# A change to a kernel

A Trainium2 kernel in raw Bass for eight cores. Each change is traced through the code before it is run; then its result is given, and at the end why.

## The reference

~~~python
import math
import jax, jax.numpy as jnp
from jax import lax
import numpy as np
D_MODEL = 2048
BATCH = 8
SEQ = 2048
DEPTH = 1
HEAD_DIM = 64
MIX_WIDTH = D_MODEL
DIFF_WIDTH = MIX_WIDTH // 2
DIFF_HEADS = DIFF_WIDTH // (2 * HEAD_DIM)
SWA_WIDTH = MIX_WIDTH - DIFF_WIDTH
SWA_Q_HEADS = SWA_WIDTH // HEAD_DIM
SWA_KV_HEADS = SWA_Q_HEADS // 4
SWA_GROUP = SWA_Q_HEADS // SWA_KV_HEADS
WINDOW = 128
Q_BLOCK = 128
D_FF = -(-8 * D_MODEL // (3 * 256)) * 256
RMS_EPS = 1e-5
DIFF_Q_COLS = DIFF_HEADS * 2 * HEAD_DIM
DIFF_K_COLS = DIFF_HEADS * 2 * HEAD_DIM
DIFF_V_COLS = DIFF_HEADS * 2 * HEAD_DIM
SWA_Q_COLS = SWA_Q_HEADS * HEAD_DIM
SWA_K_COLS = SWA_KV_HEADS * HEAD_DIM
SWA_V_COLS = SWA_KV_HEADS * HEAD_DIM
IN_COLS = DIFF_Q_COLS + DIFF_K_COLS + DIFF_V_COLS + SWA_Q_COLS + SWA_K_COLS + SWA_V_COLS
def alibi_slopes(n_heads):
    return np.array([2.0 ** (-8.0 * (h + 1) / n_heads) for h in range(n_heads)], dtype=np.float32)
def lambda_init_fn(layer_idx):
    return 0.8 - 0.6 * math.exp(-0.3 * layer_idx)
def rmsnorm(x, w):
    xf = x.astype(jnp.float32)
    y = xf * lax.rsqrt(jnp.mean(xf * xf, axis=-1, keepdims=True) + RMS_EPS)
    return (y * w.astype(jnp.float32)).astype(x.dtype)
def diff_attention(q, k, v, lq1, lk1, lq2, lk2, subln_w, lambda_init):
    B, S = q.shape[0], q.shape[1]
    nblk = S // Q_BLOCK
    lam = (jnp.exp(jnp.sum(lq1.astype(jnp.float32) * lk1.astype(jnp.float32)))
           - jnp.exp(jnp.sum(lq2.astype(jnp.float32) * lk2.astype(jnp.float32)))
           + lambda_init)
    slopes = jnp.asarray(alibi_slopes(DIFF_HEADS))
    scale = HEAD_DIM ** -0.5
    kpos = jnp.arange(S)
    qb = q.reshape(B, nblk, Q_BLOCK, DIFF_HEADS, 2, HEAD_DIM).transpose(1, 0, 2, 3, 4, 5)
    def one_block(args):
        qblk, n = args
        qpos = n * Q_BLOCK + jnp.arange(Q_BLOCK)
        s = jnp.einsum('bqhcd,bkhcd->bhcqk', qblk, k).astype(jnp.float32) * scale
        dist = (qpos[:, None] - kpos[None, :]).astype(jnp.float32)
        s = s - slopes[None, :, None, None, None] * dist
        s = jnp.where(dist >= 0, s, -jnp.inf)
        p = jax.nn.softmax(s, axis=-1)
        a = p[:, :, 0] - lam * p[:, :, 1]
        return jnp.einsum('bhqk,bkhe->bqhe', a.astype(v.dtype), v)
    o = lax.map(one_block, (qb, jnp.arange(nblk)))
    o = o.transpose(1, 0, 2, 3, 4).reshape(B, S, DIFF_HEADS, 2 * HEAD_DIM)
    o = rmsnorm(o, subln_w) * (1.0 - lambda_init)
    return o.reshape(B, S, DIFF_HEADS * 2 * HEAD_DIM)
def swa_sink_attention(q, k, v, sinks):
    B, S = q.shape[0], q.shape[1]
    nblk = S // WINDOW
    scale = HEAD_DIM ** -0.5
    qb = q.reshape(B, nblk, WINDOW, SWA_KV_HEADS, SWA_GROUP, HEAD_DIM)
    def band(t):
        tp = jnp.pad(t, ((0, 0), (WINDOW, 0), (0, 0), (0, 0)))
        tb = tp.reshape(B, nblk + 1, WINDOW, SWA_KV_HEADS, HEAD_DIM)
        return jnp.concatenate([tb[:, :-1], tb[:, 1:]], axis=2)
    kb, vb = band(k), band(v)
    s = jnp.einsum('bnqhgd,bnkhd->bnhgqk', qb, kb).astype(jnp.float32) * scale
    i = jnp.arange(WINDOW)[:, None]
    j = jnp.arange(2 * WINDOW)[None, :]
    dist = WINDOW + i - j
    blk = jnp.arange(nblk)[:, None, None]
    valid = (dist >= 0) & (dist < WINDOW) & (blk * WINDOW - WINDOW + j >= 0)
    slopes = jnp.asarray(alibi_slopes(SWA_Q_HEADS)).reshape(SWA_KV_HEADS, SWA_GROUP)
    s = s - slopes[:, :, None, None] * dist.astype(jnp.float32)
    s = jnp.where(valid[None, :, None, None], s, -jnp.inf)
    sink = jnp.broadcast_to(
        sinks.astype(jnp.float32).reshape(SWA_KV_HEADS, SWA_GROUP)[None, None, :, :, None, None],
        s.shape[:-1] + (1,))
    p = jax.nn.softmax(jnp.concatenate([s, sink], axis=-1), axis=-1)[..., :-1]
    o = jnp.einsum('bnhgqk,bnkhd->bnqhgd', p.astype(v.dtype), vb)
    return o.reshape(B, S, SWA_Q_HEADS * HEAD_DIM)
def setup_inputs(seed: int = 0) -> dict:
    key = jax.random.key(seed)
    ks = jax.random.split(key, 16)
    f32 = jnp.float32
    nrm = lambda k, shape, s: jax.random.normal(k, shape, f32) * s
    return {
        "x": nrm(ks[0], (BATCH, SEQ, D_MODEL), 1.0),
        "attn_norm_w": 1.0 + nrm(ks[1], (DEPTH, D_MODEL), 0.02),
        "w_in": nrm(ks[2], (DEPTH, D_MODEL, IN_COLS), D_MODEL ** -0.5),
        "lambda_q1": nrm(ks[3], (DEPTH, HEAD_DIM), 0.1),
        "lambda_k1": nrm(ks[4], (DEPTH, HEAD_DIM), 0.1),
        "lambda_q2": nrm(ks[5], (DEPTH, HEAD_DIM), 0.1),
        "lambda_k2": nrm(ks[6], (DEPTH, HEAD_DIM), 0.1),
        "subln_w": 1.0 + nrm(ks[7], (DEPTH, 2 * HEAD_DIM), 0.02),
        "sinks": nrm(ks[8], (DEPTH, SWA_Q_HEADS), 0.5),
        "w_out": nrm(ks[9], (DEPTH, MIX_WIDTH, D_MODEL), MIX_WIDTH ** -0.5),
        "ffn_norm_w": 1.0 + nrm(ks[10], (DEPTH, D_MODEL), 0.02),
        "w_gate": nrm(ks[11], (DEPTH, D_MODEL, D_FF), D_MODEL ** -0.5),
        "w_up": nrm(ks[12], (DEPTH, D_MODEL, D_FF), D_MODEL ** -0.5),
        "w_down": nrm(ks[13], (DEPTH, D_FF, D_MODEL), D_FF ** -0.5),
        "final_norm_w": 1.0 + nrm(ks[14], (D_MODEL,), 0.02),
    }
def reference(x, attn_norm_w, w_in, lambda_q1, lambda_k1, lambda_q2, lambda_k2, subln_w,
              sinks, w_out, ffn_norm_w, w_gate, w_up, w_down, final_norm_w):
    B, S = x.shape[0], x.shape[1]
    splits = np.cumsum([DIFF_Q_COLS, DIFF_K_COLS, DIFF_V_COLS, SWA_Q_COLS, SWA_K_COLS]).tolist()
    for l in range(DEPTH):
        lambda_init = lambda_init_fn(l)
        h = rmsnorm(x, attn_norm_w[l])
        proj = jnp.einsum('bsd,dc->bsc', h, w_in[l])
        qa, ka, va, qs, ksw, vs = jnp.split(proj, splits, axis=-1)
        oa = diff_attention(
            qa.reshape(B, S, DIFF_HEADS, 2, HEAD_DIM),
            ka.reshape(B, S, DIFF_HEADS, 2, HEAD_DIM),
            va.reshape(B, S, DIFF_HEADS, 2 * HEAD_DIM),
            lambda_q1[l], lambda_k1[l], lambda_q2[l], lambda_k2[l], subln_w[l], lambda_init)
        ob = swa_sink_attention(
            qs.reshape(B, S, SWA_Q_HEADS, HEAD_DIM),
            ksw.reshape(B, S, SWA_KV_HEADS, HEAD_DIM),
            vs.reshape(B, S, SWA_KV_HEADS, HEAD_DIM),
            sinks[l])
        mixed = jnp.concatenate([oa, ob], axis=-1)
        x = x + jnp.einsum('bsc,cd->bsd', mixed, w_out[l])
        h = rmsnorm(x, ffn_norm_w[l])
        g = jnp.einsum('bsd,df->bsf', h, w_gate[l])
        u = jnp.einsum('bsd,df->bsf', h, w_up[l])
        x = x + jnp.einsum('bsf,fd->bsd', jax.nn.silu(g) * u, w_down[l])
    return rmsnorm(x, final_norm_w)
~~~

## The kernel

This version passes the check below. Parts that the changes do not touch are left out, as marked.

~~~python
import math
from dataclasses import dataclass, field
import numpy as np
import concourse.bass as bass
import concourse.mybir as mybir
from concourse.bass_utils import run_bass_kernel_spmd
F32 = mybir.dt.float32
BF16 = mybir.dt.bfloat16
AF = mybir.ActivationFunctionType
ALU = mybir.AluOpType
AX = mybir.AxisListType
S = 2048
D = 2048
NK = 16
GT = 512
EPS = 1e-5
LAMBDA_INIT = 0.8 - 0.6 * math.exp(-0.3 * 0)
SLOPE_D = [2.0 ** (-8.0 * (h + 1) / 8) for h in range(8)]
SLOPE_S = [2.0 ** (-8.0 * (h + 1) / 16) for h in range(16)]
NSLOT = 5
NOBF = 2
XAHEAD = 4
NPT = 4
LAG = 3
THIRDS = [(0, 15), (15, 30), (30, 44)]
SPANS = [(t, 0, GT) for _ in range(2) for t in range(4)] + [(0, 0, GT), (1, 0, GT), (2, 0, GT),
                                                           (3, 0, 256), (3, 256, 384), (3, 384, GT)]
NSPAN = len(SPANS)
UNITS = ([("d", h) for h in range(7, 1, -1)] + [("w", c, i) for c in range(2) for i in range(4)]
         + [("d", 1), ("d", 0)])
KBUF = [0, 1, 0, 1, 0, 1] + [0] * 4 + [1] * 4 + [0, 1]
VBUF = [0, 0, 1, 1, 0, 0] + [1] * 8 + [0, 0]
VSET = {4: 2, 6: 4, 14: 3}
def heads_of(u):
    return [u[1], u[1]] if u[0] == "d" else [8 * u[1] + u[2], 8 * u[1] + 4 + u[2]]
def chunk_of(u):
    return u[1] if u[0] == "d" else 8 + 4 * u[1] + u[2]
def qk_columns():
    cols = [np.arange(128) + h * 128 for h in range(8)]
    cols += [np.arange(128) + 1024 + h * 128 for h in range(8)]
    for c in range(2):
        for i in range(4):
            a, b = 8 * c + i, 8 * c + 4 + i
            cols.append(np.concatenate([np.arange(64) + 3072 + a * 64, np.arange(64) + 3072 + b * 64]))
    cols += [np.arange(128) + 4096 + c * 128 for c in range(2)]
    return cols
def v_columns():
    cols = [np.concatenate([np.arange(128) + 2048 + h * 128 for h in (a, a - 1)]) for a in (7, 5, 3, 1)]
    return cols + [np.arange(256) + 4352]
def out_rows():
    rows = [np.arange(1024)]
    for c in range(2):
        for i in range(4):
            for hd in (8 * c + i, 8 * c + 4 + i):
                rows.append(1024 + hd * 64 + np.arange(64))
    return np.concatenate(rows)
@dataclass
class Dense:
# ... lines 59 to 64 left out
    cost: float = 1.0
    first: bool = False
    k0: int = 0
    bank: int = 0
    cols: tuple = (0, GT)
    sid: int = -1
    seq: int = 0
@dataclass
class Item:
    job: int
    mms: list
    exps: list
    blocks: list
    masks: list
    first: bool = False
    last: bool = False
BIAS_G = [(h, dd) for h in range(7, 1, -1) for dd in range(-3, 13)]
BIAS_D = [(0, h, d) for h in (1, 0) for d in range(5)] + [(1, h, d) for h in range(16) for d in range(2)]
BIAS_AT = {("g",) + b: n for n, b in enumerate(BIAS_G)}
BIAS_AT.update({b: len(BIAS_G) + n for n, b in enumerate(BIAS_D)})
NBIAS = len(BIAS_AT)
def far(h, d):
    return d > 0 and SLOPE_D[h] * (128 * (d - 1) + 1) > 124.0
def items_of(u, g, job):
    T0 = 4 * g
    out = []
    if u[0] == "d" and u[1] >= 2:
        h = u[1]
        for kt in range(T0):
            nq = sum(not far(h, T0 + j - kt) for j in range(4))
            if nq:
                b = BIAS_AT["g", h, T0 - kt]
                out.append(Item(job, [(kt, 0, nq, 0)], [(0, nq * 128, (b, b))],
                                [(kt, q, q * 128) for q in range(nq)], []))
        b = [BIAS_AT["g", h, -j] for j in range(4)]
        out.append(Item(job, [(T0, 0, 4, 0)], [(0, 512, (b[0], b[0]))],
                        [(T0, q, q * 128) for q in range(4)], [(0, 1, "C")]))
        out.append(Item(job, [(T0 + 1, 1, 3, 0), (T0 + 3, 3, 1, 384)],
# ... lines 103 to 121 left out
class Plan:
    def __init__(self):
        self.steps = []
        self.groups = []
        self.items = []
        self.jobs = []
# ... lines 128 to 132 left out
        self.banks = list(range(8))
# ... lines 134 to 137 left out
    def step(self, *s):
        self.steps.append(s)
    def bank(self):
        b = self.banks[self.turn % len(self.banks)]
        self.turn += 1
        return b
    def piece(self, *p):
        self.pieces.append(p)
        self.piece_last.append(-1)
        r = len(self.pieces) - 1
        slot = r if r <= NSLOT else (r - 1) % NSLOT
        self.slot.append(slot)
        self.slot_turn.append(self.slot[:r].count(slot) + 1)
        return r
    def follower(self, r):
        return None if r == NSLOT else r + NSLOT + (1 if r < NSLOT else 0)
    def begin(self, grp):
        n = len(self.groups)
        self.groups.append(grp)
        grp.bank = self.bank()
        grp.first = any(self.piece_last[r] < 0 for r in grp.pieces)
        kind = {"o": "x2", "d": "x2"}.get(grp.kind, grp.kind)
        self.empty[kind] += 1
        grp.seq = self.empty[kind]
        for r in grp.pieces:
            self.piece_last[r] = n
        return n
    def projections(self, units):
        out = []
        for n in units:
            u = UNITS[n]
            first_of_c = u[0] == "w" and u[2] == 0
            qrow = u[1] if u[0] == "d" else 16 + 4 * u[1] + u[2]
            r = self.piece("wi", qrow)
            out += [Dense("q", qrow, tg, [r], n) for tg in range(4)]
            if u[0] == "d" or first_of_c:
                krow = 8 + u[1] if u[0] == "d" else 24 + u[1]
                r = self.piece("wi", krow)
                out += [Dense("k", krow, tg, [r], n) for tg in range(4)]
            if n in VSET:
                rs = [self.piece("wv", VSET[n], half) for half in range(2)]
                out += [Dense("v", VSET[n], tt, rs, n, count=32, cost=0.5) for tt in range(8)]
        return out
    def whole(self, grp, empty=True):
        n = self.begin(grp)
        self.step("mm", n, 0, grp.count)
        if empty:
            self.step("ev", n)
        self.release(n)
        return n
    def release(self, n):
        for r in self.groups[n].pieces:
            if r in self.final and self.final[r] == id(self.groups[n]):
                if self.follower(r) is not None:
                    self.step("ld", self.follower(r))
    def stretch(self, groups):
        assert not self.rest
        self.rest = groups
        for grp in groups:
            for r in grp.pieces:
                self.final[r] = id(grp)
    def fill(self, cost):
        self.owed += cost
        while self.rest and self.owed >= 0.5:
            grp = self.rest[0]
            if self.done == 0:
                self.current = self.begin(grp)
            k = min(grp.count - self.done, max(1, int(self.owed / grp.cost + 0.5)))
            self.step("mm", self.current, self.done, self.done + k)
            self.owed -= k * grp.cost
            self.done += k
            if self.done == grp.count:
                self.rest.pop(0)
                self.done = 0
                self.step("ev", self.current)
                self.release(self.current)
                self.after_group()
    def after_group(self):
        for f in self.hooks:
            f()
    def flush(self):
        self.fill(1e6)
        self.owed = 0.0
    def run_jobs(self, jobs, reserve):
        lists = []
        for (n, g) in jobs:
            j = len(self.jobs)
            its = items_of(UNITS[n], g, j)
            first = len(self.items) + sum(len(x) for x in lists)
            lists.append(its)
            self.jobs.append((n, g, first, first + len(its) - 1))
        total = sum(len(x) for x in lists)
        work = sum((grp.count - (self.done if i == 0 else 0)) * grp.cost for i, grp in enumerate(self.rest))
        each = max(0.0, work - reserve * len(jobs)) / total
        boundary = min(reserve, work / len(jobs))
        for its in lists:
            for it in its:
                self.items.append(it)
                i = len(self.items) - 1
                self.step("qk", i)
                if i >= 1 and self.items[i - 1].masks:
                    self.step("mk", i - 1)
                self.fill(each / 2)
                self.later()
                if i >= LAG:
                    self.pv(i - LAG, boundary)
                self.fill(each / 2)
                self.rest_of_output()
    def pv(self, i, boundary):
        if self.items[i].first:
            self.fill(boundary)
        self.step("pv", i)
        if self.items[i].last:
            j = self.items[i].job
            self.step("f1", j)
            self.half_done.append(j)
            self.due.append([1, j])
    def rest_of_output(self):
        while self.half_done:
            self.step("f1b", self.half_done.pop(0))
    def later(self):
        for d in list(self.due):
            d[0] -= 1
            if d[0] < 0:
                self.due.remove(d)
                self.step("f2", d[1])
                self.step("tr", d[1])
    def drain(self, last_masks=True):
        n = len(self.items)
        if self.items[n - 1].masks:
            self.step("mk", n - 1)
        for i in range(n - LAG, n):
            self.fill(3)
            self.later()
            self.pv(i, 6)
            self.fill(3)
            self.rest_of_output()
        for _ in range(3):
            self.fill(3)
            self.later()
    def build(self):
        self.final = {}
        self.owed = 0.0
        self.due = []
        self.hooks = []
        self.half_done = []
        self.opening()
        self.banks, self.turn = [0, 1], 0
        nu = len(UNITS)
        for s in range(nu - 2):
            self.stretch(self.projections([s + 1]))
            self.run_jobs([(s, g) for g in range(4)], 12 if UNITS[s][0] == "d" else 6)
            self.flush()
        p = self.projections([nu - 1])
        self.stretch([p[4 * (i % 2) + i // 2] for i in range(8)])
        kept = self.rest[-2:]
        self.rest = self.rest[:-2]
        self.run_jobs([(nu - 2, g) for g in range(4)] + [(nu - 1, 0), (nu - 1, 1)], 6)
        self.flush()
        self.rest = kept
        self.run_jobs([(nu - 1, 2)], 12)
        self.flush()
        self.outproj_a(nu)
        self.outproj_b()
        self.ffn(0)
        self.ffn(1)
    def opening(self):
        q, k = self.piece("wi", UNITS[0][1]), self.piece("wi", 8 + UNITS[0][1])
        v = [[self.piece("wv", a, half) for half in range(2)] for a in range(2)]
        for r in range(NSLOT + 1):
            self.step("ld", r)
        waiting = []
        for tg in range(4):
            gq, gk = Dense("q", UNITS[0][1], tg, [q]), Dense("k", 8 + UNITS[0][1], tg, [k])
            gv = [Dense("v", a, 2 * tg + i, v[a], 2 * a, count=32, cost=0.5) for a in range(2) for i in range(2)]
            if tg == 3:
                for grp in (gq, gk, gv[1], gv[3]):
                    for r in grp.pieces:
                        self.final[r] = id(grp)
            self.step("x", tg, 0)
            if tg:
                self.step("rb", tg - 1)
            for n in waiting[:2]:
                self.step("ev", n)
            self.step("x", tg, 1)
            for n in waiting[2:]:
                self.step("ev", n)
            waiting = [self.begin(gq), self.begin(gk)]
            for i in range(NK):
                for n in waiting:
                    self.step("mm", n, i, i + 1)
            for n in waiting:
                self.release(n)
            waiting.append(self.whole(gv[0], False))
            self.step("S", tg, self.bank())
            waiting.append(self.whole(gv[1], False))
            self.step("B", tg, self.bank())
            waiting += [self.whole(x, False) for x in gv[2:]]
        self.step("rb", 3)
        for n in waiting:
            self.step("ev", n)
    def outproj_a(self, nu):
        self.step("xa", 0)
        while self.due:
            self.later()
        for d in range(1, XAHEAD):
            self.step("xa", d)
        groups = []
        for d in range(NK):
            r = self.piece("wo", d)
            groups += [Dense("o", d, tg, [r], sid=4 + tg) for tg in range(2)]
        groups[1], groups[2] = groups[2], groups[1]
        for grp in groups:
            for r in grp.pieces:
                self.final[r] = id(grp)
        self.hooks = [self.square_last, self.next_x]
        self.sums = []
        self.rest = groups[:12]
        self.run_jobs([(nu - 1, 3)], 12)
        self.drain()
        self.flush()
        self.banks = list(range(8))
        self.step("wide")
        self.rest = groups[12:]
        for _ in range(3):
            self.fill(8)
            self.later()
        self.flush()
        self.step("xb")
        self.sums_out()
        self.hooks = []
        assert not self.due
    def next_x(self):
        grp = self.groups[-1]
        if grp.tg == 1 and grp.a + XAHEAD < NK:
            self.step("xa", grp.a + XAHEAD)
    def square_last(self):
        grp = self.groups[-1]
        self.step("sq", grp.sid, grp.a)
        self.sums_out()
        if grp.a:
            self.sums.append((grp.sid, grp.a))
    def sums_out(self):
        while self.sums:
            self.step("ac", *self.sums.pop(0))
    def outproj_b(self):
        groups = []
# ... lines 385 to 407 left out
        fo = [(8 + tg, d) for d in range(NK) for tg in (0, 1)] if half == 1 else []
        sid = 6 if half == 0 else 8
# ... lines 410 to 450 left out
    def last_third(self):
        for d in range(7, NK):
            self.step("lw", d)
        fo = []
        for sid in range(10, NSPAN):
            tg, c0, c1 = SPANS[sid]
            for d in range(NK):
                self.whole(Dense("d", d, tg, [], count=14, k0=2, cols=(c0, c1), sid=sid))
                self.square_last()
                if sid > 10 and d == 1:
                    self.step("S", sid - 1, self.bank())
                if sid > 10 and d == 3:
                    self.step("B", sid - 1, self.bank())
                    fo += [(sid - 1, x) for x in range(NK)]
                if fo:
                    self.step("fo", *fo.pop(0))
                if fo and sid >= 12:
                    self.step("fo", *fo.pop(0))
            self.sums_out()
        for f in fo:
            self.step("fo", *f)
        self.step("S", NSPAN - 1, self.bank())
        self.step("B", NSPAN - 1, self.bank())
        for d in range(NK):
            self.step("fo", NSPAN - 1, d)
def build_nc():
    nc = bass.Bass("TRN2", target_bir_lowering=False)
    PE, ACT, DVE, POOL, SP = nc.tensor, nc.scalar, nc.vector, nc.gpsimd, nc.sync
    plan = Plan()
    steps, groups, items, jobs, pieces = plan.steps, plan.groups, plan.items, plan.jobs, plan.pieces
    def din(name, shape):
        return nc.dram_tensor(name, shape, F32, kind="ExternalInput").ap()
    xT = din("xT", [D, S])
    wi = din("wi", [26, 128, 2048])
    wv = din("wv", [5, 2, 128, 2048])
    wo = din("wo", [16, 128, 2048])
    wg = din("wg", [44, 128, 2048])
    wu = din("wu", [44, 128, 2048])
    wd = din("wd", [16, 128, 44 * 128])
    params = din("params", [128, 448])
    out = nc.dram_tensor("out", [D, S], F32, kind="ExternalOutput").ap()
    x2s = nc.dram_tensor("x2s", [32, 128, GT], F32, kind="Internal").ap()
    xT_k = xT.rearrange("(k p) n -> p k n", p=128)
    base = 16512
    at_a, at_b = base, base + 65536
    at_c = at_b + 65536
    at_e = at_c + 47616
    at_d = at_e + 8192
    at_f = at_d + NSLOT * 4096
    def at(name, shape, dt, offset):
        return nc.alloc_sbuf_tensor_at(name, shape, dt, offset=offset)
    hT = at("hT", [128, NK, S], BF16, at_a)
    X2 = at("X2", [128, NK, 1024], F32, at_a)
    stage = [at(f"stage{i}", [128, NK, GT], F32, at_b + i * 32768) for i in range(2)]
    OB = at("OB", [128, NK, S], BF16, at_b)
    Qb = [at(f"Q{i}", [128, S], BF16, at_c + i * 4096) for i in range(2)]
    Kb = [at(f"K{i}", [128, S], BF16, at_c + 8192 + i * 4096) for i in range(2)]
    Vd = [at(f"Vd{i}", [128, 16, 2, 130], BF16, at_c + 16384 + i * 8448) for i in range(2)]
    Vs = at("Vs", [128, 16, 4, 66], BF16, at_c + 16384 + 8448)
    pT = at("pT", [128, NPT, 2, GT], BF16, at_c + 33280)
    ost = at("ost", [128, 4, 128], F32, at_c + 41472)
    sqo = at("sqo", [128, 4, 128], F32, at_c + 43520)
# ... lines 513 to 518 left out
    XS = at("XS", [128, 8, GT], F32, at_c + 16384)
    RS = at("RS", [128, 3, GT], F32, at_c + 41472)
# ... lines 521 to 524 left out
    def const(name, shape, dt):
        n = 2 if dt == BF16 else 4
        for q in shape[1:]:
            n *= q
        t = at(name, shape, dt, place["at"])
        place["at"] += (n + 31) // 32 * 32
        return t
# ... lines 532 to 558 left out
    ps = nc.alloc_psum_tensor("ps", [128, 8, GT], F32)
    def sem(name):
        return nc.alloc_semaphore(name)
# ... lines 562 to 570 left out
    s_st = [sem(f"s_st{d}") for d in range(NK)]
    s_sl = sem("s_sl")
# ... lines 573 to 580 left out
    s_exp = sem("s_exp")
# ... lines 582 to 588 left out
    s_fr = sem("s_fr")
# ... lines 590 to 594 left out
    s_fo = sem("s_fo")
# ... lines 596 to 598 left out
    exp_end, mk_end, diff_seq = [], [], {}
    ne = nm = 0
    for it in items:
# ... lines 602 to 628 left out
    for i, it in enumerate(items):
        for (kt, q, col) in it.blocks:
            last_of[it.job, q] = i
    def q_row(u):
        return u[1] if u[0] == "d" else 16 + 4 * u[1] + u[2]
    def k_row(u):
        return 8 + u[1] if u[0] == "d" else 24 + u[1]
    def v_set(u):
        return (7 - u[1]) // 2 if u[0] == "d" else 4
    def v_block(n, kt, m):
        u = UNITS[n]
        if u[0] == "d":
            return Vd[VBUF[n]][:, kt, 1 - u[1] % 2, :]
        return Vs[:, kt, 2 * u[1] + m, :]
    def pv_place(n, m, q):
        if UNITS[n][0] == "w":
            return 5 + m, q * 66
        return (5 + m, q * 130) if q < 3 else (7, m * 130)
    def tile_of(tg, d, c0=0, c1=GT):
        return X2[:, d, tg % 2 * GT + c0:tg % 2 * GT + c1]
    def acc_of(sid):
        tg, c0, c1 = SPANS[sid]
        return acc_in[tg % 2][:] if sid < 4 else rbc[:, 2 + tg % 2, c0:c1]
    def rbc_of(sid):
        tg, c0, c1 = SPANS[sid]
        return rbc[:, tg if sid < 4 else tg % 2, c0:c1]
    def kept(d, f):
        return OB[:, d % 8 * 2 + f // 7, d // 8 * 1024 + f % 7 * 128:d // 8 * 1024 + (f % 7 + 1) * 128]
    def score_bank(i, m):
        return 2 + (2 * i + m) % 3
    def slot(r):
        s = plan.slot[r]
        return wr[:, s, :] if s < NSLOT else wx[:]
    def turned(j):
        return s_tr[j % NOBF], 64 * (j // NOBF + 1)
    def pe_program():
        freed = [None] * 8
        st = {"x2": 0, "glu": 0, "third": -1}
        def take(b, sem_, value):
            if freed[b] is not None:
                PE.wait_ge(*freed[b])
            freed[b] = (sem_, value)
        def inputs(n, grp, i):
            if grp.kind == "q" and grp.unit == 0:
                PE.wait_ge(s_hT, grp.tg * 16 + i + 1)
            if grp.kind == "o" and i == 0 and grp.a == 0:
                last_j = len(jobs) - 4 + grp.tg
                for j in range(last_j - NOBF + 1, last_j + 1):
                    PE.wait_ge(*turned(j))
            if grp.kind == "g" and i == 0 and grp.a == 0:
                PE.wait_ge(s_h2, 16 * (grp.tg + 1) if grp.tg < 2 else 64)
            if grp.kind == "d" and i == 0 and st["third"] != (grp.tg // 2, grp.k0):
                PE.wait_ge(s_glu, st["glu"] - 2)
            if grp.kind == "d" and i == grp.count - 1 and st["third"] != (grp.tg // 2, grp.k0):
                PE.wait_ge(s_glu, st["glu"])
                st["third"] = (grp.tg // 2, grp.k0)
        def dense(n, a, b):
            grp = groups[n]
            if a == 0:
                take(grp.bank, n_sum[grp.kind], grp.seq)
                if not grp.pieces and grp.sid == 10:
                    PE.wait_ge(s_wl[grp.a], 32)
                if grp.first:
                    for r in grp.pieces:
                        PE.wait_ge(s_w[plan.slot[r]], 16 * plan.slot_turn[r])
            for i in range(a, b):
                inputs(n, grp, i)
# ... lines 696 to 702 left out
                else:
                    rhs = {"q": hT, "k": hT, "d": act}.get(grp.kind, OB)
                    c = (grp.tg % 2 if grp.kind == "d" else grp.tg) * GT
                    c0, c1 = grp.cols
                    ins = PE.matmul(out=ps[:, grp.bank, c0:c1],
                                    lhsT=w[:, i * 128:(i + 1) * 128] if grp.pieces else kept(grp.a, i),
                                    rhs=rhs[:, i, c + c0:c + c1], start=(i == 0), stop=(i == grp.count - 1))
                if i == grp.count - 1:
                    ins.then_inc(s_dg, 1)
            if grp.kind == "u" and b == grp.count:
                st["glu"] += 1
        def scores(i):
            it = items[i]
            n, g, first, last = jobs[it.job]
            u = UNITS[n]
            if it.first:
                PE.wait_ge(s_qke, max(qk_ready["q", q_row(u), g], qk_ready["k", k_row(u), g]))
            if i >= 1:
                PE.wait_ge(s_exp, exp_end[i - 1][0])
            else:
                for m in range(3):
                    take(2 + m, s_exp, 1)
            for x, (kt, q0, nq, col) in enumerate(it.mms):
                for m in range(2):
                    r = slice(m * 64, (m + 1) * 64)
                    c = (4 * g + q0) * 128
                    ins = PE.matmul(out=ps[:, score_bank(i, m), col:col + nq * 128],
                                    lhsT=Kb[KBUF[n]][r, kt * 128:(kt + 1) * 128],
                                    rhs=Qb[n % 2][r, c:c + nq * 128], start=True, stop=True)
                    if x == len(it.mms) - 1:
                        ins.then_inc(s_qk, 1)
        def values(i):
            it = items[i]
            n, g, first, last = jobs[it.job]
            u = UNITS[n]
            if it.first:
                if it.job:
                    PE.wait_ge(s_fr, it.job)
                else:
                    for b in (5, 6, 7):
                        take(b, s_fr, 1)
                PE.wait_ge(s_vev, v_ready[v_set(u), 2 * g + 1])
                st["opened"] = set()
                if u[0] == "w" and jobs[it.job - 1][0] != n and UNITS[n - 1][0] == "d":
                    PE.wait_ge(s_von, 3)
            if it.masks:
                PE.wait_ge(s_msk, mk_end[i])
            else:
                PE.wait_ge(s_exp, exp_end[i][1])
            for x, (kt, q, col) in enumerate(it.blocks):
                for m in range(2):
                    b, c = pv_place(n, m, q)
                    v = v_block(n, kt, m)
                    w = 130 if u[0] == "d" else 66
                    ins = PE.matmul(out=ps[:, b, c:c + w], lhsT=pT[:, i % NPT, m, col:col + 128], rhs=v,
                                    start=b not in st["opened"], stop=last_of[it.job, q] == i, skip_group_check=True)
                    st["opened"].add(b)
            ins.then_inc(s_pv, 1)
        def sums(sid, b):
            acc = acc_of(sid)
            n = (SPANS[sid][2] - SPANS[sid][1]) // 128
            take(b, s_v, sid + 1)
            PE.wait_ge(s_ac, ac_done[sid])
            for j in range(n):
                ins = PE.matmul(out=ps[:, b, j:j + 1], lhsT=acc[:, j * 128:(j + 1) * 128], rhs=ones[:, 0:1],
                                start=(j == 0), stop=True, skip_group_check=True)
            ins.then_inc(s_S, 1)
        def spread(sid, b):
            take(b, s_rb, sid + 1)
            PE.wait_ge(s_rs, sid + 1)
            for j in range((SPANS[sid][2] - SPANS[sid][1]) // 128):
                ins = PE.matmul(out=ps[:, b, j * 128:(j + 1) * 128],
                                lhsT=rst[:, sid, j:j + 1].broadcast_to([128, 128]), rhs=identf[:],
                                start=(j == 0), stop=True, skip_group_check=True)
            ins.then_inc(s_B, 1)
        PE.wait_ge(s_set_pool, 12)
        PE.wait_ge(s_von, 2)
        for s in steps:
            if s[0] == "wide":
# ... lines 782 to 787 left out
            elif s[0] == "qk":
                scores(s[1])
            elif s[0] == "pv":
                values(s[1])
            elif s[0] == "S":
                sums(*s[1:])
            elif s[0] == "B":
                spread(*s[1:])
    def act_program():
        st = {"ring": 0}
        b_at = {}
        def exps(i):
            it = items[i]
            if i == 0:
                ACT.wait_ge(s_ac, 60)
            if i >= NPT:
                ACT.wait_ge(s_pv, i - NPT + 1)
            for m in range(2):
                ACT.wait_ge(s_qk, 2 * i + m + 1)
                for (col, nc_, b) in it.exps:
                    ACT.activation(out=pT[:, i % NPT, m, col:col + nc_], in_=ps[:, score_bank(i, m), col:col + nc_],
                                   func=AF.Exp, scale=0.125, bias=bias[:, b[m]:b[m] + 1]).then_inc(s_exp, 1)
        def square(sid, k, src):
            if k == 0:
                if sid >= 2:
                    ACT.wait_ge(s_S, min(sid - 1, 10))
                dst = acc_of(sid)
            else:
                r = st["ring"]
                st["ring"] += 1
                n = 3 if sid < 4 else 2
                if r >= n:
                    ACT.wait_ge(s_ac, r - n + 1)
                dst = sq_in[:, r % 3, :] if sid < 4 else sqr[:, r % 2, SPANS[sid][1]:SPANS[sid][2]]
            ACT.activation(out=dst, in_=src, func=AF.Square).then_inc(s_sq, 1)
        def empty(n):
            grp = groups[n]
            if grp.kind == "v":
                ACT.wait_ge(s_dg, n + 1)
                if grp.a < 2:
                    ACT.wait_ge(s_rs, grp.tg // 2 + 1)
                for j in range(2):
# ... lines 830 to 835 left out
                    ins = ACT.activation(out=dst, in_=src, func=AF.Copy, scale=rst[:, t // 4, t % 4:t % 4 + 1])
                ins.then_inc(s_vev, 1)
            elif grp.kind == "g":
                ACT.wait_ge(s_dg, n + 1)
# ... lines 840 to 843 left out
        def rstd_out(sid):
            ACT.wait_ge(s_B, sid + 1)
            if sid in (4, 5):
                ACT.wait_ge(s_qke, 104)
            elif sid in (6, 7):
                ACT.wait_ge(s_h2, 32)
            elif sid in (8, 9):
                ACT.wait_ge(s_h2, 64)
            elif sid >= 10:
                ACT.wait_ge(s_fo, 32)
            ACT.activation(out=rbc_of(sid), in_=ps[:, b_at[sid], 0:SPANS[sid][2] - SPANS[sid][1]],
                           func=AF.Copy).then_inc(s_rb, 1)
        def constants():
            ACT.wait_ge(s_set_dve, 4)
            ACT.activation(out=lsm[:, 2:4], in_=lsm[:, 0:2], func=AF.Exp).then_inc(s_set_act, 1)
            ACT.wait_ge(s_set_pool, 12)
            for h in range(16):
                ACT.activation(out=sinkp[:, h:h + 1], in_=Td[:, 0:1], func=AF.Exp, scale=SLOPE_S[h],
                               bias=sinkbc[:, h:h + 1]).then_inc(s_set_act, 1)
# ... lines 863 to 885 left out
    def dve_program():
        st = {"sq": 0, "ac": 0, "dch": 0, "h2": 0, "x2": {}}
        sq_at = {}
        def chained(ins):
            ins.then_inc(s_dch, 1)
            st["dch"] += 1
        def add_square(sid, k):
            DVE.wait_ge(s_sq, sq_at[sid, k])
            if st["ac"]:
                DVE.wait_ge(s_ac, st["ac"])
            r = st["ac"]
            acc = acc_of(sid)
            src = sq_in[:, r % 3, :] if sid < 4 else sqr[:, r % 2, SPANS[sid][1]:SPANS[sid][2]]
            st["ac"] += 1
            DVE.tensor_tensor(out=acc, in0=acc, in1=src, op=ALU.add).then_inc(s_ac, 1)
# ... lines 901 to 949 left out
        def mask(i):
            it = items[i]
            DVE.wait_ge(s_exp, exp_end[i][1])
            for x, (col, nb, which) in enumerate(it.masks):
                tile = (maskC if which == "C" else maskP)[:]
                for m in range(2 if nb > 1 else 1):
# ... lines 956 to 959 left out
                    else:
                        blk = pT[:, i % NPT, :, col:col + 128]
                        ins = DVE.tensor_tensor(out=blk, in0=blk, in1=tile.unsqueeze(1).broadcast_to([128, 2, 128]),
                                                op=ALU.mult)
            ins.then_inc(s_msk, 1)
        def diff_output(j, last):
            DVE.wait_ge(s_pv, last + 1)
            o5 = ps[:, 5, 0:390].rearrange("p (q e) -> p q e", e=130)
            o6 = ps[:, 6, 0:390].rearrange("p (q e) -> p q e", e=130)
# ... lines 969 to 979 left out
            for q in range(4):
                src = o6[:, q, 0:128] if q < 3 else o7[:, 1, 0:128]
                ins = DVE.scalar_tensor_tensor(out=ost[:, q, :], in0=src, scalar=rn[:, q:q + 1], in1=ost[:, q, :],
                                               op0=ALU.mult, op1=ALU.add)
            ins.then_inc(s_fr, 1)
        def head_squares(j):
            DVE.wait_ge(s_fr, j + 1)
            chained(DVE.tensor_tensor(out=sqo[:], in0=ost[:], in1=ost[:], op=ALU.mult))
            DVE.wait_ge(s_dch, st["dch"])
            chained(DVE.tensor_reduce(out=ssq[:], in_=sqo[:], axis=AX.X, op=ALU.add))
            DVE.wait_ge(s_dch, st["dch"])
            DVE.tensor_scalar(out=vq[:], in0=ssq[:], scalar1=1.0 / 128, scalar2=EPS, op0=ALU.mult,
                              op1=ALU.add).then_inc(s_vq, 1)
        def window_output(j, u, last):
            DVE.wait_ge(s_pv, last + 1)
            o = [ps[:, 5 + m, 0:264].rearrange("p (q e) -> p q e", e=66) for m in range(2)]
            for m in range(2):
# ... lines 997 to 1003 left out
            for m in range(2):
                ins = DVE.tensor_tensor(out=obf[:, j % NOBF, :, m * 64:(m + 1) * 64], in0=o[m][:, :, 0:64],
                                        in1=rden[:, m, :].unsqueeze(2).broadcast_to([128, 4, 64]), op=ALU.mult)
            ins.then_inc(s_fr, 1)
        def normalised(j):
            DVE.wait_ge(s_rq, diff_seq[j])
            if j >= NOBF:
                DVE.wait_ge(*turned(j - NOBF))
            for q in range(4):
                ins = DVE.scalar_tensor_tensor(out=obf[:, j % NOBF, q, :], in0=ost[:, q, :], scalar=rq[:, q:q + 1],
                                               in1=sublnbc, op0=ALU.mult, op1=ALU.mult)
            ins.then_inc(s_obf, 1)
        def ffn_input(tg, k):
            if tg < 2:
# ... lines 1018 to 1029 left out
        def final(sid, d):
            tg, c0, c1 = SPANS[sid]
            if d == 0:
                DVE.wait_ge(s_rb, sid + 1)
            DVE.wait_ge(s_x2, x2_at[sid, d])
            dst = tile_of(tg, d, c0, c1)
            DVE.scalar_tensor_tensor(out=dst, in0=dst, scalar=nw[:, 2, d:d + 1], in1=rbc_of(sid),
                                     op0=ALU.mult, op1=ALU.mult).then_inc(s_fo, 1)
        def constants():
            DVE.wait_ge(s_par, 16)
# ... lines 1040 to 1103 left out
    def pool_program():
        st = {"set": 0}
        def made(ins):
            ins.then_inc(s_set_pool, 1)
            st["set"] += 1
        def selected(tile, op, fill, base_, pattern, cm):
            POOL.wait_ge(s_set_pool, st["set"])
            made(POOL.affine_select(out=tile[:], in_=tile[:], compare_op=op, fill=fill, base=base_, pattern=pattern,
                                    channel_multiplier=cm))
        def source(name, a, *more):
            if name == "wi":
                return wi[a], 2048
            if name == "wv":
                return wv[a, more[0]], 2048
            if name == "wd":
                f0, f1 = THIRDS[more[0]]
                return wd[a][:, f0 * 128:f1 * 128], (f1 - f0) * 128
            return {"wo": wo, "wg": wg, "wu": wu}[name][a], 2048
        def load(r):
            if r >= len(pieces):
                return
            if r > NSLOT:
                POOL.wait_ge(s_dg, plan.piece_last[before[r]] + 1)
            src, n = source(*pieces[r])
            POOL.dma_start(out=slot(r)[:, 0:n], in_=src).then_inc(s_w[plan.slot[r]], 16)
        def load_kept(d):
            if d == 0:
                POOL.wait_ge(s_dg, last_in[0] + 1)
            if d == 8:
                POOL.wait_ge(s_dg, last_in[1] + 1)
            for h in range(2):
                f0 = (THIRDS[2][0] + 7 * h) * 128
                c = d // 8 * 1024
                POOL.dma_start(out=OB[:, d % 8 * 2 + h, c:c + 896], in_=wd[d][:, f0:f0 + 896]).then_inc(s_wl[d], 16)
        before = {plan.follower(r): r for r in range(len(pieces))}
# ... lines 1139 to 1181 left out
    def sp_program():
        st = {"fo": 0, "sq": 64}
        sq_at = {}
        def x_load(tg):
            if tg == 1:
                SP.wait_ge(s_w[3], 16)
            if tg >= 2:
                SP.wait_ge(s_hT, 16 * (tg - 1))
                SP.wait_ge(s_sq, 16 * (tg - 1))
            for q in range(4):
                SP.dma_start(out=stage[tg % 2][:, 4 * q:4 * q + 4, :],
                             in_=xT_k[:, 4 * q:4 * q + 4, tg * GT:(tg + 1) * GT]).then_inc(s_x[tg % 2][q], 16)
        def second_half_x(j):
            d, tg = j // 2, 2 + j % 2
            if j >= 8:
                SP.wait_ge(s_xt[j % 8], 16 * (j // 8))
                SP.wait_ge(s_sq, sq_at[(j - 8) // 2, 2 + j % 2])
            SP.dma_start(out=XS[:, j % 8, :],
                         in_=xT[d * 128:(d + 1) * 128, tg * GT:(tg + 1) * GT]).then_inc(s_xl[j % 8], 16)
        SP.dma_start(out=par[:], in_=params).then_inc(s_par, 16)
        x_load(0)
        for tg in range(1, 4):
            x_load(tg)
        for s in steps:
            if s[0] == "xa":
                d = s[1]
                if d == 0:
                    SP.wait_ge(s_dg, 144)
                SP.dma_start(out=X2[:, d, :], in_=xT[d * 128:(d + 1) * 128, 0:1024]).then_inc(s_xa[d], 16)
            elif s[0] == "xb":
                SP.wait_ge(s_pv, len(items))
                for j in range(8):
                    second_half_x(j)
            elif s[0] == "tr":
                j = s[1]
                n, g, first, last = jobs[j]
                if j in diff_seq:
                    SP.wait_ge(s_obf, diff_seq[j])
                else:
                    SP.wait_ge(s_fr, j + 1)
                for q in range(4):
                    t = g * GT + q * 128
# ... lines 1224 to 1228 left out
            elif s[0] == "sq":
                sid, d = s[1:]
                st["sq"] += 1
                if sid in (6, 7):
                    j = 2 * d + sid - 6
                    sq_at[d, sid - 4] = st["sq"]
                    SP.wait_ge(s_x2, x2_at[sid, d])
                    SP.dma_start(out=x2s[j], in_=XS[:, j % 8, :]).then_inc(s_xt[j % 8], 16)
            elif s[0] == "rl":
                j = s[1]
                SP.wait_ge(s_xt[j % 8], 16 * (j // 8 + 1))
                if j == 0:
                    for x in range(len(jobs) - NOBF, len(jobs)):
                        SP.wait_ge(*turned(x))
                if j >= 3:
                    SP.wait_ge(s_h2, 32 + j - 2)
                SP.dma_start(out=RS[:, j % 3, :], in_=x2s[j]).then_inc(s_rl[j % 3], 16)
            elif s[0] == "fo":
                sid, d = s[1:]
                tg, c0, c1 = SPANS[sid]
                st["fo"] += 1
                SP.wait_ge(s_fo, st["fo"])
                SP.dma_start(out=out[d * 128:(d + 1) * 128, tg * GT + c0:tg * GT + c1],
                             in_=tile_of(tg, d, c0, c1)).then_inc(s_st[d] if sid < 10 else s_sl, 16)
            elif s[0] == "xr":
                d = s[1]
                SP.wait_ge(s_st[d], 32)
                SP.dma_start(out=X2[:, d, :].rearrange("p (t n) -> p t n", t=2),
                             in_=x2s[2 * d:2 * d + 2].rearrange("j p n -> p j n")).then_inc(s_xa[d], 16)
        for d in range(NK):
            SP.wait_ge(s_st[d], 32)
        SP.wait_ge(s_sl, 16 * 16 * (NSPAN - 10))
    pe_program()
    act_program()
    dve_program()
    pool_program()
    sp_program()
    return nc
_NC_CACHE = {}
def kernel(x, attn_norm_w, w_in, lambda_q1, lambda_k1, lambda_q2, lambda_k2, subln_w, sinks, w_out,
           ffn_norm_w, w_gate, w_up, w_down, final_norm_w):
    f = lambda a: np.ascontiguousarray(np.asarray(a, dtype=np.float32))
    x = f(x)
    w_in, w_out, w_gate, w_up, w_down = (f(w)[0] for w in (w_in, w_out, w_gate, w_up, w_down))
    def by_column(w, cols):
        return w[:, cols].reshape(-1, 128, len(cols)).transpose(1, 0, 2).reshape(128, -1)
    vset = [by_column(w_in, c) for c in v_columns()]
    norms = [f(attn_norm_w)[0], f(ffn_norm_w)[0], f(final_norm_w)]
    small = [f(a)[0] for a in (sinks, subln_w, lambda_q1, lambda_k1, lambda_q2, lambda_k2)]
    shared = {
# ... lines 1279 to 1284 left out
        "params": f(np.concatenate([w.reshape(16, 128).T for w in norms] + [np.tile(v, (128, 1)) for v in small], axis=1)),
# ... lines 1286 to 1293 left out
~~~

## The check

Each version is built for the chip and then run in the instruction-level simulator with its race detector on. The run must end, and the outputs must be finite and agree with the reference within bounds. A version can fail by a data race, a semaphore race, a deadlock, NaN or inf, wrong values, a read of memory that it has not written, or a refusal by the build. The simulator fills memory that was never written with NaN and refuses most reads of bytes that still belong to an earlier tile. The race detector takes semaphore waits and drains, with what follows from them, as order. Queue order serves between TensorE's matmuls and transposes, except in the row-tile case below; on another engine it does not order a compute instruction's write after an earlier compute instruction's read, whatever the distance. It also counts as data races, when nothing orders them, two engines on one PSUM bank and 32-partition quadrant, reads included; two matmuls from different row tiles of one tiling mode into one bank and quadrant; and two Pool instructions in which different Q7 cores both read or both write the same 16 partitions, the cores being counted from each operand's start partition. A wait on an engine's compute instruction covers its earlier compute instructions. Most reads of SBUF or PSUM bytes last written under another tensor's name are refused, padding included.

## Change 1, to the kernel above

~~~diff
--- before.py
+++ after.py
@@ -21,7 +21,7 @@
 NOBF = 2
 XAHEAD = 4
 NPT = 4
-LAG = 3
+LAG = 2
 THIRDS = [(0, 15), (15, 30), (30, 44)]
 SPANS = [(t, 0, GT) for _ in range(2) for t in range(4)] + [(0, 0, GT), (1, 0, GT), (2, 0, GT),
                                                            (3, 0, 256), (3, 256, 384), (3, 384, GT)]
@@ -78,6 +78,7 @@
     masks: list
     first: bool = False
     last: bool = False
+    banks: tuple = ()
 BIAS_G = [(h, dd) for h in range(7, 1, -1) for dd in range(-3, 13)]
 BIAS_D = [(0, h, d) for h in (1, 0) for d in range(5)] + [(1, h, d) for h in range(16) for d in range(2)]
 BIAS_AT = {("g",) + b: n for n, b in enumerate(BIAS_G)}
@@ -230,19 +231,50 @@
         work = sum((grp.count - (self.done if i == 0 else 0)) * grp.cost for i, grp in enumerate(self.rest))
         each = max(0.0, work - reserve * len(jobs)) / total
         boundary = min(reserve, work / len(jobs))
+        paired = all(UNITS[n][0] == "w" for (n, g) in jobs)
         for its in lists:
+            if paired and len(its) == 2:
+                self.pair(its, each, boundary)
+                continue
             for it in its:
-                self.items.append(it)
-                i = len(self.items) - 1
-                self.step("qk", i)
-                if i >= 1 and self.items[i - 1].masks:
-                    self.step("mk", i - 1)
+                i = self.scores(it, (2, 3, 4))
+                if i >= 1 and self.items[i - 1].masks and i - 1 >= self.masked:
+                    self.masks(i - 1)
                 self.fill(each / 2)
                 self.later()
                 if i >= LAG:
-                    self.pv(i - LAG, boundary)
+                    self.values_to(i - LAG, boundary)
                 self.fill(each / 2)
                 self.rest_of_output()
+    def scores(self, it, banks):
+        it.banks = tuple(banks[(self.score_turn + m) % len(banks)] for m in range(2))
+        self.score_turn += 2
+        self.items.append(it)
+        self.step("qk", len(self.items) - 1)
+        return len(self.items) - 1
+    def masks(self, i):
+        if self.items[i].masks and i >= self.masked:
+            self.step("mk", i)
+        self.masked = max(self.masked, i + 1)
+    def values_to(self, last, boundary):
+        while self.valued <= last:
+            self.pv(self.valued, boundary)
+            self.valued += 1
+    def pair(self, its, each, boundary):
+        first = len(self.items)
+        for i in range(self.masked, first):
+            self.masks(i)
+        self.score_turn = 0
+        for it in its:
+            self.scores(it, (2, 3, 4, 7))
+        self.fill(each)
+        self.later()
+        self.values_to(first - 1, boundary)
+        self.rest_of_output()
+        self.fill(each / 2)
+        self.masks(first)
+        self.fill(each / 2)
+        self.masks(first + 1)
     def pv(self, i, boundary):
         if self.items[i].first:
             self.fill(boundary)
@@ -264,9 +296,8 @@
                 self.step("tr", d[1])
     def drain(self, last_masks=True):
         n = len(self.items)
-        if self.items[n - 1].masks:
-            self.step("mk", n - 1)
-        for i in range(n - LAG, n):
+        self.masks(n - 1)
+        for i in range(self.valued, n):
             self.fill(3)
             self.later()
             self.pv(i, 6)
@@ -283,6 +314,8 @@
         self.half_done = []
         self.opening()
         self.banks, self.turn = [0, 1], 0
+        self.score_turn = 0
+        self.masked = self.valued = 0
         nu = len(UNITS)
         for s in range(nu - 2):
             self.stretch(self.projections([s + 1]))
@@ -346,7 +379,7 @@
         for d in range(NK):
             r = self.piece("wo", d)
             groups += [Dense("o", d, tg, [r], sid=4 + tg) for tg in range(2)]
-        groups[1], groups[2] = groups[2], groups[1]
+        groups[:6] = groups[0:6:2] + groups[1:6:2]
         for grp in groups:
             for r in grp.pieces:
                 self.final[r] = id(grp)
@@ -464,7 +497,7 @@
                     fo += [(sid - 1, x) for x in range(NK)]
                 if fo:
                     self.step("fo", *fo.pop(0))
-                if fo and sid >= 12:
+                if fo and sid == 12:
                     self.step("fo", *fo.pop(0))
             self.sums_out()
         for f in fo:
@@ -490,6 +523,7 @@
     params = din("params", [128, 448])
     out = nc.dram_tensor("out", [D, S], F32, kind="ExternalOutput").ap()
     x2s = nc.dram_tensor("x2s", [32, 128, GT], F32, kind="Internal").ap()
+    out_k = out.rearrange("(k p) n -> p k n", p=128)
     xT_k = xT.rearrange("(k p) n -> p k n", p=128)
     base = 16512
     at_a, at_b = base, base + 65536
@@ -654,8 +688,6 @@
         return rbc[:, tg if sid < 4 else tg % 2, c0:c1]
     def kept(d, f):
         return OB[:, d % 8 * 2 + f // 7, d // 8 * 1024 + f % 7 * 128:d // 8 * 1024 + (f % 7 + 1) * 128]
-    def score_bank(i, m):
-        return 2 + (2 * i + m) % 3
     def slot(r):
         s = plan.slot[r]
         return wr[:, s, :] if s < NSLOT else wx[:]
@@ -663,7 +695,8 @@
         return s_tr[j % NOBF], 64 * (j // NOBF + 1)
     def pe_program():
         freed = [None] * 8
-        st = {"x2": 0, "glu": 0, "third": -1}
+        last_exp = {}
+        st = {"exp": 0, "x2": 0, "glu": 0, "third": -1}
         def take(b, sem_, value):
             if freed[b] is not None:
                 PE.wait_ge(*freed[b])
@@ -717,16 +750,22 @@
             u = UNITS[n]
             if it.first:
                 PE.wait_ge(s_qke, max(qk_ready["q", q_row(u), g], qk_ready["k", k_row(u), g]))
-            if i >= 1:
-                PE.wait_ge(s_exp, exp_end[i - 1][0])
-            else:
-                for m in range(3):
-                    take(2 + m, s_exp, 1)
+            owner = [last_exp.get(b, 0) for b in it.banks]
+            if 7 in it.banks and 7 not in last_exp:
+                PE.wait_ge(s_fr, it.job - 1)
+            if i == 0:
+                for b in (2, 3, 4):
+                    take(b, s_exp, 1)
+            elif max(owner) > st["exp"]:
+                st["exp"] = max(owner)
+                PE.wait_ge(s_exp, st["exp"])
+            for m in range(2):
+                last_exp[it.banks[m]] = exp_end[i][m]
             for x, (kt, q0, nq, col) in enumerate(it.mms):
                 for m in range(2):
                     r = slice(m * 64, (m + 1) * 64)
                     c = (4 * g + q0) * 128
-                    ins = PE.matmul(out=ps[:, score_bank(i, m), col:col + nq * 128],
+                    ins = PE.matmul(out=ps[:, it.banks[m], col:col + nq * 128],
                                     lhsT=Kb[KBUF[n]][r, kt * 128:(kt + 1) * 128],
                                     rhs=Qb[n % 2][r, c:c + nq * 128], start=True, stop=True)
                     if x == len(it.mms) - 1:
@@ -738,6 +777,8 @@
             if it.first:
                 if it.job:
                     PE.wait_ge(s_fr, it.job)
+                    if u[0] == "d" and 7 in last_exp:
+                        PE.wait_ge(s_exp, last_exp.pop(7))
                 else:
                     for b in (5, 6, 7):
                         take(b, s_fr, 1)
@@ -805,7 +846,7 @@
             for m in range(2):
                 ACT.wait_ge(s_qk, 2 * i + m + 1)
                 for (col, nc_, b) in it.exps:
-                    ACT.activation(out=pT[:, i % NPT, m, col:col + nc_], in_=ps[:, score_bank(i, m), col:col + nc_],
+                    ACT.activation(out=pT[:, i % NPT, m, col:col + nc_], in_=ps[:, it.banks[m], col:col + nc_],
                                    func=AF.Exp, scale=0.125, bias=bias[:, b[m]:b[m] + 1]).then_inc(s_exp, 1)
         def square(sid, k, src):
             if k == 0:
@@ -1247,9 +1288,14 @@
                 sid, d = s[1:]
                 tg, c0, c1 = SPANS[sid]
                 st["fo"] += 1
-                SP.wait_ge(s_fo, st["fo"])
-                SP.dma_start(out=out[d * 128:(d + 1) * 128, tg * GT + c0:tg * GT + c1],
-                             in_=tile_of(tg, d, c0, c1)).then_inc(s_st[d] if sid < 10 else s_sl, 16)
+                if sid < NSPAN - 2:
+                    SP.wait_ge(s_fo, st["fo"])
+                    SP.dma_start(out=out[d * 128:(d + 1) * 128, tg * GT + c0:tg * GT + c1],
+                                 in_=tile_of(tg, d, c0, c1)).then_inc(s_st[d] if sid < 10 else s_sl, 16)
+                elif d % 4 == 3:
+                    SP.wait_ge(s_fo, st["fo"])
+                    SP.dma_start(out=out_k[:, d - 3:d + 1, tg * GT + c0:tg * GT + c1],
+                                 in_=X2[:, d - 3:d + 1, tg % 2 * GT + c0:tg % 2 * GT + c1]).then_inc(s_sl, 16)
             elif s[0] == "xr":
                 d = s[1]
                 SP.wait_ge(s_st[d], 32)
@@ -1257,7 +1303,7 @@
                              in_=x2s[2 * d:2 * d + 2].rearrange("j p n -> p j n")).then_inc(s_xa[d], 16)
         for d in range(NK):
             SP.wait_ge(s_st[d], 32)
-        SP.wait_ge(s_sl, 16 * 16 * (NSPAN - 10))
+        SP.wait_ge(s_sl, 16 * (16 * (NSPAN - 12) + 4 * 2))
     pe_program()
     act_program()
     dve_program()
~~~

### Trace

1. Hunks in order.
- `LAG = 2`: values trail scores by two items instead of three.
- `Item.banks`: each item carries its two PSUM score banks.
- `run_jobs`, `scores`, `masks`, `values_to`, `pair`: window jobs with two items issue both scores together, on banks (2,3,4,7).
- `drain`, `build`: the counters `masked`, `valued` and `score_turn`.
- `groups[:6]` is reordered in `outproj_a`.
- In `last_third`, the second `fo` pop happens at sid 12 only.
- `out_k` is a view of `out`.
- PE `scores`: waits through `last_exp` per bank, plus a wait on `s_fr` for the first use of bank 7. PE `values`: a diff job pops bank 7 and waits on `s_exp`.
- ACT reads `it.banks`.
- SP groups the stores of sids 12 and 13 by four chunks. The closing `s_sl` count changes.

2. Left out in part: `items_of` (the window branch), `prepare`, the ACT, DVE and Pool step dispatch, and the "wide" branch. Nothing is assumed about them beyond what the printed shapes force.

3. LAG and the pT ring. Unpaired item i: qk(i), then pv(i-2). `ACT.wait_ge(s_pv, i - NPT + 1)` needs items up to i-4 valued, and pv(i-3) was issued before qk(i). For a pair at f, f+1 with values issued to f-3: exps(f+1) needs `s_pv >= f-2`, which is items 0..f-3, already issued. In the next pair, exps(f+3) needs `s_pv >= f`, and `values_to(first - 1)` of the pair at f issued item f-1. No cycle is seen there.

4. Masks. On entering a pair, `for i in range(self.masked, first)` issues any missing one. Then f and f+1 are issued inside the pair, before their pv in the next pair. When a diff job follows, `i - 1 >= self.masked` stops a second mask. The drain's `masks(n - 1)` has the same guard.

5. Banks 2, 3 and 4. `last_exp[b]` stores `exp_end[i][m]`, and PE waits for the maximum of the two owners unless a wait at least that high was already made. For a pair, f gets (2,3) and f+1 gets (4,7). The next pair's f+2 waits for the exp of item f on bank 3. Since ACT issues exps in item order, a higher count covers the lower ones. The reset `score_turn = 0` does no harm, because the waits follow real owners.

6. Bank 7, which `pv_place` gives to diff jobs: `return (5 + m, q * 130) if q < 3 else (7, m * 130)`. UNITS 0..5 are diff units with four jobs each, so jobs 0..23 are diff and job 24 is ("w",0,0), g=0. Does job 24 form a pair? A window job has one or two key tiles for each of four query tiles: seven blocks at g=0 and eight otherwise. `pT` and a score bank hold 512 columns, which is four blocks per m. So g=0 needs at least two items, and 4+3 blocks makes exactly two. The exact packing is in the lines left out; three items would take the unpaired path.

7. With two items, pair(job 24) is traced. Let f be its first item. The loop for job 23 ended at item f-1 with `values_to(f-3)`; `flush` only fills dense work. So pv(f-2) and pv(f-1) of job 23 are still to come. In `pair`, both `self.scores` calls precede `self.values_to(first - 1)`. PE order is therefore qk(f) on (2,3), qk(f+1) on (4,7), dense work, pv(f-2), pv(f-1).

8. What guards the bank 7 write? `PE.wait_ge(s_fr, it.job - 1)` with it.job = 24 waits for 23, meaning jobs 0..22 have left PSUM. Job 23's first pv already waited for that same 23. So nothing protects job 23's q=3 sums, which sit in bank 7 columns 0..259. The score matmul has `start=True` and writes bank 7 over those sums. Job 23 (h=2, g=3) ends with diagonal items such as `(T0 + 3, 3, 1, 384)`, whose q=3 block targets bank 7 through pv issued afterwards, with start off since bank 7 is in `st["opened"]`.

9. Consequences. ACT's exps(f+1), m=1, reads bank 7 after `s_qk` reaches 2(f+1)+2. PE's pv(f-2) or pv(f-1) writes bank 7 after waiting only on `mk_end` or `exp_end` of its own item. Neither waits on the exp of f+1, so that ACT read and the PE write are unordered on one bank and quadrants. The Trainium skill's PSUM page says two engines on one bank and quadrant collide, and that a `first_mm` write clears the bank's bits. The q=3 output of job 23 would also be wrong.

10. Counter-hypothesis: if g=0 has other than two items, the first pair is job 25, the wait is 24, and jobs 0..23 are all out of PSUM. Job 24's unpaired items issue job 23's pv first, and its pending values use banks 5 and 6. Under that reading the guard is exactly right. The `len(its) == 2` test allows it, though block counts favour two.

11. Leaving the window units: the first diff value does `PE.wait_ge(s_exp, last_exp.pop(7))`, so ACT's last read of bank 7 precedes the pv write. That closes the exit side.

12. The outproj order becomes d0t0, d1t0, d2t0, d0t1, d1t1, d2t1. The waits on `turned` sit at a==0 for each tg, so the first group of each tg still carries them. Pieces 0..2 stay live within five slots, and each one's final group is its t1. xa 0..3 are issued ahead. Squares and adds run in the same sequence, (4,1),(4,2),(5,1),(5,2), so the ring index agrees.

13. Output stores. NSPAN is 14, and sids 12 and 13 are each 128 columns of tg 3. At d%4==3, `s_fo` is at its running count, which covers the four chunks. Source and destination are both [128,4,128]. Increments on `s_sl`: 2·16 + 2·4 = 40, times 16 = 640. The closing wait is 16·(16·2+8) = 640. It agrees. For pops, sid 12 takes two per d and empties sid 11's sixteen by d=10; sid 13 leaves three for the tail loop.

14. Weighing: everything closes except entry to bank 7. With the natural two items at g=0, bank 7 is taken while job 23 still accumulates there, and ACT's read races PE's remaining pv writes on every schedule. Wrong values follow, but the race is met first. The doubt is the unseen window item list. The forecast is a data race on PSUM bank 7.

Verdict before the run: it fails with a data race (chance of passing: 36 in 100).

### Result

The version produced NaN or inf.

~~~text
NonfiniteError: dt.float32@ps_set+3712:[[4096, 128], [1, 384]]_acted has 8606 nonfinite elements, 17.508951822916664%
~~~

## Trying a fix

Steps 7 and 8 found it. Offset 3712 is 7·512+128: ACT's exp reads bank 7, columns 128 to 511. Job 23's sums reach column 259; of those 132·128 = 16896 elements, 8606 overflow. The values must precede the pair, and PE must await their DVE read.

~~~diff
--- before.py
+++ after.py
@@ -266,4 +266,6 @@
             self.masks(i)
         self.score_turn = 0
+        if UNITS[self.jobs[self.items[first - 1].job][0]][0] == "d":
+            self.values_to(first - 1, boundary)
         for it in its:
             self.scores(it, (2, 3, 4, 7))
@@ -753,5 +755,5 @@
             owner = [last_exp.get(b, 0) for b in it.banks]
             if 7 in it.banks and 7 not in last_exp:
-                PE.wait_ge(s_fr, it.job - 1)
+                PE.wait_ge(s_fr, 1 + max(j for j in range(it.job) if UNITS[jobs[j][0]][0] == "d"))
             if i == 0:
                 for b in (2, 3, 4):
~~~

Job 23's masks, remaining values and `f1` now stand before the pair's scores, so the wait for 24 on `s_fr` can be met and bank 7 is empty when the scores enter it. Later window pairs keep their order. The new risk is that `f2` of job 23 comes one pair sooner, though still after `f1b`. A second fault in the shorter lag, the reordered output groups or the left-out buffer guards could show; a pass is more likely than not. Chance of passing: 77 in 100.

The patched version passed the check.

The run bears out the placement of bank 7: with job 23's values and `f1` before the first pair's scores, and the wait on `s_fr` at 24, the check passes; the patched version was not run on a chip. This cures the fault. It gives up the overlap of both score items with job 23's last two values, though only the second item uses bank 7. The pass does not prove the other hunks one by one.

## Why change 1 failed

Where an earlier job's sums are still needed, a `start=True` matmul may enter the same bank and 32-partition quadrants only after that job has added its last sum there and, where the matmul overwrites the columns of those sums, had them read out. The rule comes from the code. In the passing kernel `score_bank` never reached bank 7. A chip would be harmed too (not run): sums are lost, and the Trainium skill's PSUM page makes ACT reading while TensorE writes one bank and quadrant a collision.

The trace in hindsight. Steps 6 to 9 reached the cause. Step 14 went wrong: "Wrong values follow, but the race is met first." That order was assumed. Step 9 had already followed the late pv into the bank that ACT exponentiates, but put no magnitude on it.

The printed `SLOPE_D[2]` is 0.125, and `(h, dd) for h in range(7, 1, -1) for dd in range(-3, 13)` gives key tiles up to three past the group start. With a per-key bias (its values are not printed) a late key may weigh about e^(0.125·255), near e^32. A sum of that size, times 0.125, inside `AF.Exp` likely overflows in the run itself where it is positive. The message gives only a count: it does not say that the 8606 elements are all overflows or all lie in columns 128 to 259.

Step 10's doubt was already small by step 6's block count, 4 + 3 blocks, and the message agrees: its 384 columns on bank 7 are three blocks. Step 9's other harm, job 23's wrong q=3 sums, has the same root and goes in the patched version, where its pv comes first. The SP count of 640 in step 13 stands.

To carry over. When a software pipeline lends an accumulator bank to a new use, list the still-unissued work of the previous job at the first trip and compare it with the exact count the guard waits for. Where the intruding data is then exponentiated, estimate its size before choosing between a race and an overflow.
